# A change to a kernel

A Trainium2 kernel in raw Bass. Each change is traced through the code before it is run; then its result is given, and at the end why.

## The inputs

From the reference program:

~~~python
D_MODEL = 2048
BATCH = 1
SEQ = 512
DEPTH = 1
DEC_BATCH = 1
DEC_SEQ = 32
PAST_LEN = 128
CHUNK = 64
EPS = 1e-6
NEG = -1e30
GLA_HEADS = 4
GLA_DK = D_MODEL // 2 // GLA_HEADS
GLA_DV = D_MODEL // GLA_HEADS
GLA_GATE_RANK = 16
GLA_TAU = 16.0
SWA_HEADS = 16
SWA_KV_HEADS = 4
SWA_GROUP = SWA_HEADS // SWA_KV_HEADS
SWA_HEAD_DIM = 64
SWA_WINDOW = 128
SWA_BACK_CHUNKS = SWA_WINDOW // CHUNK
N_MEM = 256
MEM_HEADS = 4
MEM_HEAD_DIM = 256
REL_BUCKETS = 32
REL_MAX_DIST = 128
PEER_HEADS = 8
PEER_N_KEYS = 128
PEER_N_EXPERTS = PEER_N_KEYS * PEER_N_KEYS
PEER_QDIM = 256
PEER_TOPK = 16
PEER_BLOCK = 128
IN_SIZES = (GLA_HEADS * GLA_DK, GLA_HEADS * GLA_DK, GLA_HEADS * GLA_DV, GLA_HEADS * GLA_DV, GLA_GATE_RANK,
            SWA_HEADS * SWA_HEAD_DIM, SWA_KV_HEADS * SWA_HEAD_DIM, SWA_KV_HEADS * SWA_HEAD_DIM,
            MEM_HEADS * MEM_HEAD_DIM, 3 * D_MODEL)
IN_TOTAL = sum(IN_SIZES)
kernel_name = 'hybrid_stream_gla_swa_mem_peer'
~~~

The reference program's inputs, by name, type and shape:

~~~text
x_prompt: float32 [1, 512, 2048]
x_sample: float32 [1, 32, 2048]
mem_prompt: float32 [1, 256, 2048]
cache_mem_k: float32 [1, 1, 256, 4, 256]
cache_mem_v: float32 [1, 1, 256, 4, 256]
cache_swa_k: float32 [1, 1, 128, 4, 64]
cache_swa_v: float32 [1, 1, 128, 4, 64]
state_gla: float32 [1, 1, 4, 256, 512]
g_mix: float32 [1, 2048]
w_in: float32 [1, 2048, 14864]
w_gla_a2: float32 [1, 16, 1024]
b_gla_a: float32 [1, 1024]
g_gla_o: float32 [1, 512]
w_gla_o: float32 [1, 2048, 2048]
swa_sinks: float32 [1, 16]
w_swa_o: float32 [1, 1024, 2048]
g_mem: float32 [1, 2048]
w_mem_kv: float32 [1, 2048, 2048]
w_mem_o: float32 [1, 1024, 2048]
w_out: float32 [1, 2048, 2048]
rel_table: float32 [32, 16]
g_ffn: float32 [1, 2048]
w_peer_q: float32 [1, 2048, 2048]
g_peer_q: float32 [1, 256]
peer_keys: float32 [1, 8, 2, 128, 128]
peer_u: float32 [1, 16384, 2048]
peer_v: float32 [1, 16384, 2048]
g_final: float32 [2048]
~~~

## The kernel

This version passes the check below. Parts that the changes do not touch are left out, as marked.

~~~python
import math
from contextlib import ExitStack
import numpy as np
import concourse.bass as bass
from concourse import mybir
F32 = mybir.dt.float32
F32R = mybir.dt.float32r
U32 = mybir.dt.uint32
BF16 = mybir.dt.bfloat16
ALU = mybir.AluOpType
ACT = mybir.ActivationFunctionType
AX_X = mybir.AxisListType.X
P = 128
D_MODEL = 2048
KD = D_MODEL // P
SEQ, DEC_SEQ = 512, 32
T = SEQ + DEC_SEQ
HALF = T // 2
HALVES = ((0, HALF), (HALF, HALF))
N_MEM = 256
EPS = 1e-6
CHUNK = 64
N_CHUNKS = SEQ // CHUNK
BLOCKS = [(c * CHUNK, CHUNK) for c in range(N_CHUNKS)] + [(SEQ, DEC_SEQ)]
GLA_HEADS, GLA_DK, GLA_DV, GLA_RANK, GLA_TAU = 4, 256, 512, 16, 16.0
SWA_HEADS, SWA_KV, SWA_GROUP, SWA_HD, SWA_WINDOW = 16, 4, 4, 64, 128
BAND = SWA_WINDOW + CHUNK
MEM_HEADS, MEM_HD = 4, 256
REL_BUCKETS, REL_MAX_DIST = 32, 128
PEER_HEADS, N_KEYS, PEER_HD, TOPK = 8, 128, 256, 16
# ... lines 31 to 38 left out
TD = 416
SPARSE = T - TD
SLOTS = PEER_HEADS * TOPK
VSET = 4
# ... lines 43 to 79 left out
LOWEST = -3.0e38
C_IDENT, C_ONES, C_IOTA, C_TRI = 0, 128, 256, 384
# ... lines 82 to 85 left out
G_MIX, G_MEM, G_FFN, G_FINAL, G_GLA, G_PEER, G_ALL = 0, 16, 32, 48, 64, 68, 70
class Steps:
    def __init__(self, sem, names, ahead=()):
        self.sem, self.names, self.next, self.ahead = sem, list(names), 0, list(ahead)
        self.first = list(ahead)
    def did(self, name):
        if self.first:
            assert self.first[0] == name, (self.first, name)
            self.first.pop(0)
            return self.sem, 1
        assert self.names[self.next] == name, (self.names[self.next], name)
        self.next = (self.next + 1) % len(self.names)
        return self.sem, 1
    def skip(self, *names):
        for name in names:
            self.did(name)
    def at(self, name, turn=0):
        if name in self.ahead:
            if isinstance(turn, int) and turn == 0:
                return self.ahead.index(name) + 1
            turn = turn - 1
        return turn * len(self.names) + (self.names.index(name) + len(self.ahead) + 1)
def needed(value):
    return not isinstance(value, int) or value > 0
WAITED = {}
def held(engine):
    engine.sem_inc(WAITED[0], 1)
# ... lines 113 to 124 left out
class Core:
    def __init__(self, nc, ctx, io):
        self.nc, self.io = nc, io
        self.ps = ctx.enter_context(nc.psum_tensor("ps", [P, 8, 512], F32))
# ... lines 129 to 131 left out
        self.const = ctx.enter_context(nc.sbuf_tensor("const_sb", [P, C_ALL], F32))
        self.gain = ctx.enter_context(nc.sbuf_tensor("gain_sb", [P, G_ALL], F32))
        sem = lambda name: ctx.enter_context(nc.semaphore(name))
# ... lines 135 to 145 left out
        self.ones = self.const[:, C_ONES:C_ONES + P]
        self.eps = self.const[:, C_EPS:C_EPS + 1]
    def sem(self, name):
        return self.ctx.enter_context(self.nc.semaphore(name))
# ... lines 150 to 215 left out
    def acc_view(self, buf, rows=P):
        return self.ps[0:rows, 2 * buf:2 * buf + 2, 0:HALF]
def halves_of(x):
    return x.rearrange("p (h t) -> p h t", h=2)
def parts(x, k, halves=HALVES):
    return [x[:, k, t0:t0 + n] for t0, n in halves]
class Norm:
    def __init__(self, core, ctx, name, x, n_chunks, n, gain_at, hi, lo, bank, x_ready, x_value=16, sb=None):
        nc = core.nc
        sb = sb or (lambda s, shape: ctx.enter_context(nc.sbuf_tensor(f"{name}_{s}", shape, F32)))
        self.core, self.x, self.n_chunks, self.n, self.gain_at = core, x, n_chunks, n, gain_at
        self.hi, self.lo = hi, lo
        self.sq, self.std, self.rstd = sb("sq", [P, 2, n]), sb("std", [P, n]), sb("rstd", [P, n])
# ... lines 229 to 250 left out
    def root(self, act):
        act.wait_ge(self.sq_used, self.n_chunks)
        act.activation(self.std[:, :].rearrange("p (h t) -> p h t", h=2), self.sum_view, ACT.Sqrt,
                       bias=self.core.eps, scale=1.0 / (self.n_chunks * P)).then_inc(self.std_ready, 1)
# ... lines 255 to 264 left out
        for out, (t0, n) in zip(self.sum, self.halves):
# ... lines 266 to 270 left out
    def invert(self, dve):
        dve.wait_ge(self.std_ready, 1)
        dve.reciprocal(self.rstd[:, :], self.std[:, :]).then_inc(self.rstd_ready, 1)
    def scale(self, dve, out=None):
# ... lines 275 to 297 left out
    def __init__(self, core, name, hi, lo, at, func, to, pieces=2):
        self.core, self.hi, self.lo, self.at, self.func, self.to = core, hi, lo, at, func, to
# ... lines 300 to 304 left out
        after = n if after is None else after
# ... lines 306 to 308 left out
        before = lambda k: (lo_ready[0], lo_ready[1] + k // lo_ready[2] + 1) if lo_ready else None
# ... lines 310 to 337 left out
def stage_memory_kv(core, h_hi, h_lo, kv, kv_stored):
    nc, io = core.nc, core.io
    FOUR, SQUARES, X_SUM, X_SCALE, POOL_FIRST = 4, 3, 6, 7, RING
    with ExitStack() as ctx:
        sb = lambda name, shape, dt=F32: ctx.enter_context(nc.sbuf_tensor(f"mem_{name}", shape, dt))
        x = sb("x", [P, KD, N_MEM])
        hi, lo = sb("hi", [P, KD, N_MEM], F32R), sb("lo", [P, KD, N_MEM], F32R)
        squares, std, rstd = sb("squares", [P, N_MEM]), sb("std", [P, N_MEM]), sb("rstd", [P, N_MEM])
        x_part, x_squares, x_std = sb("x_part", [P, 2 * FOUR, T]), sb("x_squares", [P, T]), sb("x_std", [P, T])
        sem = lambda name: core.sem(f"mem_{name}")
# ... lines 348 to 354 left out
        core.spare = (x_hi_ready, KD)
# ... lines 356 to 360 left out
        sq = lambda k: x[:, k, :]
# ... lines 362 to 368 left out
        def _(sp):
            part = lambda n: slice(FOUR * n, FOUR * n + FOUR)
# ... lines 371 to 406 left out
        def _(act):
# ... lines 408 to 425 left out
            for b in range(MEM_BLOCKS):
                for piece in range(2):
# ... lines 428 to 434 left out
                    if piece == 0:
                        for k in x_squares_of(b):
                            square_x(k)
                        if b == X_SCALE:
                            act.wait_ge(sum_ready, 2)
                            act.activation(halves_of(x_std[:, :]), x_total, ACT.Sqrt, bias=core.eps,
                                           scale=1.0 / D_MODEL).then_inc(std_ready, 1)
# ... lines 442 to 446 left out
                if b == 0:
                    act.wait_ge(core.const_loaded, 16)
                    act.wait_ge(sum_ready, 1)
                    act.activation(std[:, :], total, ACT.Sqrt, bias=core.eps,
                                   scale=1.0 / D_MODEL).then_inc(std_ready, 1)
# ... lines 452 to 504 left out
class Winograd:
# ... lines 506 to 514 left out
    def __init__(self, core, hi, lo, rows, at, t_hi, t_lo, sums, pairs_done=None):
        self.core, self.hi, self.lo, self.rows, self.at = core, hi, lo, rows, at
# ... lines 517 to 643 left out
    def result(self, dve, name, n, stored):
        first, rest = slice(0, HALF), slice(HALF, T)
        m0, m1 = 2 * (n % 2), 2 * (n % 2) + 1
        part = lambda m, t: self.rows[m][:, t]
        bank = lambda p: self.core.ps[:, p, 0:HALF]
        to, a, p, after = {
            "u2": (part(m0, rest), part(m0, first), 4, None), "u3": (part(m1, first), part(m0, rest), 0, "u2"),
            "u4": (part(m0, rest), part(m0, rest), 1, "u3"), "c22": (part(m1, rest), part(m1, first), 1, "u3"),
            "c21": (part(m1, first), part(m1, first), 2, "c22"), "c11": (part(m0, first), part(m0, first), 5, "u2"),
            "c12": (part(m0, rest), part(m0, rest), 6, "u4")}[name]
# ... lines 654 to 766 left out
        core.shift = 7 * PAIRS - 4 * PAIRS
def stage_gla(core, later, rows_out, second):
    nc, io = core.nc, core.io
    KC, VC = GLA_DK // P, GLA_DV // P
    NP = SEQ // P
    PAIRS = [(n * P, P) for n in range(NP)] + [(SEQ, DEC_SEQ)]
    ps, ident = core.ps, core.ident
    with ExitStack() as ctx:
        sb = lambda name, shape: ctx.enter_context(nc.sbuf_tensor(f"gla_sb_{name}", shape, F32))
        a_low, a2, bias = second.a_low, second.a2, second.bias
# ... lines 777 to 792 left out
        ssq, std, inv = sb("ssq", [P, NP + 1]), sb("std", [P, NP + 1]), sb("inv", [P, NP + 1])
# ... lines 794 to 812 left out
        pe_s = Steps(core.sem("gla_pe"), ["z"] + units + ["att", "att_s"]
                     + [s + b for b in blocks for s in ("new", "o")] + ["new_s", "o_s", "turned"])
        act_s = Steps(core.sem("gla_act"), ["abs0", "abs1", "exp", "log", "v0", "v1", "e_pos", "e_neg", "e_rest", "v2", "v3", "v4"]
                      + units[NP + 1:] + [s + b for b in blocks for s in ("sq", "std", "o")]
                      + ["sq_s", "std_s", "o_s", "silu"])
        dve_s = Steps(core.sem("gla_dve"), ["min1", "min0", "loga", "cum0", "cum1", "rest", "rest_s", "decay",
# ... lines 819 to 839 left out
        def _(sp):
            def head(h):
                before = h - 1
                if needed(h):
# ... lines 844 to 849 left out
                    sp.dma_start(bias[:, :], cols(io["gla_bias"], KC, h)).then_inc(small_loaded, 16)
# ... lines 851 to 1007 left out
        def _(act):
# ... lines 1009 to 1011 left out
            def head(h):
# ... lines 1013 to 1017 left out
                for c in range(KC):
                    if c:
                        act.wait_ge(dve_s.sem, dve_s.at("min1", h))
                    act.activation(halves_of(z_abs[:, c, :]), core.acc_view(c), ACT.Abs,
                                   bias=bias[:, c:c + 1]).then_inc(*act_s.did(f"abs{c}"))
                act.wait_ge(act_s.sem, act_s.at("abs1", h))
                held(act)
                act.activation(z_exp[:, :, :], z_abs[:, :, :], ACT.Exp, scale=-1.0).then_inc(*act_s.did("exp"))
                act.wait_ge(act_s.sem, act_s.at("exp", h))
                held(act)
                act.activation(z_log[:, :, :], z_exp[:, :, :], ACT.Ln, bias=1.0).then_inc(*act_s.did("log"))
                side.scalar(act, at_z[0])
                def copy_values(b):
# ... lines 1031 to 1033 left out
                    act.activation(v_tok[0:w, b, :], ps[0:w, bank_of[f"v{b}"], :], ACT.Copy).then_inc(*act_s.did(f"v{b}"))
# ... lines 1035 to 1039 left out
                act.activation(e_pos[:, :, :], cum[:, :, :], ACT.Exp, scale=1.0 / GLA_TAU).then_inc(*act_s.did("e_pos"))
                act.activation(e_neg[:, :, :], cum[:, :, :], ACT.Exp, scale=-1.0 / GLA_TAU).then_inc(*act_s.did("e_neg"))
                act.wait_ge(dve_s.sem, dve_s.at("rest_s", h))
                held(act)
                act.activation(e_rest[:, :, :], rest[:, :, :], ACT.Exp, scale=1.0 / GLA_TAU).then_inc(*act_s.did("e_rest"))
# ... lines 1045 to 1050 left out
                for name in units[NP + 1:]:
# ... lines 1052 to 1055 left out
                    act.activation(k_tok[0:w, 2 * n:2 * n + n_b, :],
                                             ps[0:w, bank_of[name], 0:n_b * GLA_DK].rearrange("p (b k) -> p b k", b=n_b),
                                             ACT.Copy).then_inc(*act_s.did(name))
                place("att", h)
                for b, (t0, w) in enumerate(PAIRS):
# ... lines 1061 to 1063 left out
                    act.activation(squares[0:w, 0, 0:GLA_DV], o, ACT.Square,
                                   accum_out=ssq[0:w, b:b + 1]).then_inc(*act_s.did(name_of("sq", b)))
                    act.wait_ge(act_s.sem, act_s.at(name_of("sq", b), h))
                    held(act)
                    act.activation(std[0:w, b:b + 1], ssq[0:w, b:b + 1], ACT.Sqrt, bias=core.eps[0:w],
                                   scale=1.0 / GLA_DV).then_inc(*act_s.did(name_of("std", b)))
                    act.wait_ge(dve_s.sem, dve_s.at(name_of("inv", b), h))
                    held(act)
                    act.activation(o_tok[0:w, b, :], o, ACT.Copy,
                                   scale=inv[0:w, b:b + 1]).then_inc(*act_s.did(name_of("o", b)))
# ... lines 1074 to 1095 left out
        def _(dve):
            def head(h):
# ... lines 1098 to 1116 left out
                for name, t0, n_b, w in (("rest", 0, N_CHUNKS, CHUNK), ("rest_s", SEQ, 1, DEC_SEQ)):
                    split_in = lambda x: x[:, :, t0:t0 + n_b * w].rearrange("p c (b t) -> p (c b) t", b=n_b) \
                        if n_b == 1 else x[:, :, t0:t0 + n_b * w].rearrange("p c (b t) -> p c b t", b=n_b)
                    last = split_in(cum)[..., w - 1:w]
# ... lines 1121 to 1198 left out
                for c in range(VC):
                    gain = core.gain[:, G_GLA + c:G_GLA + c + 1]
                    dve.scalar_tensor_tensor(out[:, c, SEQ:T], ps[:, 5, c * DEC_SEQ:(c + 1) * DEC_SEQ], gain,
                                             silu[:, c, SEQ:T], ALU.mult, ALU.mult)
                    last = dve.scalar_tensor_tensor(out[:, c, 0:SEQ], ps[:, c, 0:SEQ], gain,
                                                    silu[:, c, 0:SEQ], ALU.mult, ALU.mult)
                last.then_inc(*dve_s.did("out"))
            def invert(b, h):
                w = PAIRS[b][1]
                dve.wait_ge(act_s.sem, act_s.at(name_of("std", b), h))
                held(dve)
                dve.reciprocal(inv[0:w, b:b + 1], std[0:w, b:b + 1]).then_inc(*dve_s.did(name_of("inv", b)))
# ... lines 1211 to 1224 left out
        sb = lambda name, shape: ctx.enter_context(nc.sbuf_tensor(f"ma_sb_{name}0", shape, F32))
# ... lines 1226 to 1238 left out
def stage_swa(core, later, rows_out, memory_head):
    nc, io = core.nc, core.io
    ps, ident = core.ps, core.ident
    NB = len(BLOCKS)
    N_REL = BAND + CHUNK - 1
    with ExitStack() as ctx:
        sb = lambda name, shape: ctx.enter_context(nc.sbuf_tensor(f"swa_sb_{name}", shape, F32))
        table, buckets = sb("table", [REL_BUCKETS, SWA_HEADS]), sb("buckets", [REL_BUCKETS, N_REL])
        rows = sb("rows", [SWA_HEADS, N_REL])
        bias = sb("bias", [P, SWA_KV * 2, BAND])
# ... lines 1249 to 1261 left out
        sem = lambda name: core.sem(f"swa_{name}")
# ... lines 1263 to 1277 left out
        pe_s = Steps(sem("pe"), pe_names + [f"o{NB - 1}"])
        act_s = Steps(sem("act"), act_names + [f"o{NB - 1}"])
        dve_s = Steps(sem("dve"), dve_names + [f"inv{NB - 1}", f"pn{NB - 1}"], ["cleared"])
# ... lines 1281 to 1346 left out
        def _(pe):
# ... lines 1348 to 1355 left out
            def scores(u, g):
# ... lines 1357 to 1432 left out
        def _(act):
# ... lines 1434 to 1450 left out
            def copy_out(u, g):
# ... lines 1452 to 1457 left out
                act.activation(o[:, :, t0:t0 + w],
                                         ps[0:SWA_HD, 4 + u % 2, 0:SWA_GROUP * w].rearrange("d (h t) -> d h t", t=w),
                                         ACT.Copy).then_inc(*act_s.did(f"o{u}"))
            def head(g):
# ... lines 1462 to 1465 left out
                act.activation(v_tok[0:CHUNK, full, :], ps[0:CHUNK, 4, full * SWA_HD:N_CHUNKS * SWA_HD],
                               ACT.Copy).then_inc(*act_s.did("v0"))
                act.wait_ge(pe_s.sem, pe_s.at("v1", g))
                act.activation(v_tok[0:DEC_SEQ, N_CHUNKS, :], ps[0:DEC_SEQ, 5, 0:SWA_HD], ACT.Copy).then_inc(*act_s.did("v1"))
# ... lines 1470 to 1484 left out
            act.activation(rows[:, :], ps[0:SWA_HEADS, 4, 0:N_REL], ACT.Copy).then_inc(rows_copied, 1)
# ... lines 1486 to 1491 left out
        def _(dve):
# ... lines 1493 to 1501 left out
            def masked(u, g):
# ... lines 1503 to 1512 left out
                keys = b[:, :, BAND - n_keys:BAND] if u < N_CHUNKS else b[:, :, 0:n_keys]
                dve.scalar_tensor_tensor(
                    s[0:n_rows, u % 2, :, 1:1 + n_keys],
                    ps[0:n_rows, u % 2, :].rearrange("r (pair k) -> r pair k", pair=2)[:, :, 0:n_keys],
                    SWA_HD ** -0.5, keys, ALU.mult, ALU.add).then_inc(*dve_s.did(f"s{u}"))
# ... lines 1518 to 1521 left out
            def normed(u, g):
# ... lines 1523 to 1544 left out
def stage_memory(core, later, rows_out, side, first):
    nc, io = core.nc, core.io
    ps, ident = core.ps, core.ident
    TILES = [(t0, P) for t0 in range(0, SEQ, P)] + [(SEQ, DEC_SEQ)]
    NT, KC, MC = len(TILES), MEM_HD // P, N_MEM // P
    SIDE_AT = 2
    with ExitStack() as ctx:
        sb = lambda name, shape: ctx.enter_context(nc.sbuf_tensor(f"ma_sb_{name}", shape, F32))
# ... lines 1553 to 1560 left out
        sem = lambda name: core.sem(f"ma_{name}")
# ... lines 1562 to 1572 left out
        pe_s = Steps(sem("pe"), pe_names + [f"o{NT - 1}"])
        act_s = Steps(sem("act"), act_names + [f"o{NT - 1}"])
        dve_s = Steps(sem("dve"), dve_names)
        beside = lambda h: LATER_MEM * h + (LATER_START + LATER_SWA * SWA_KV)
        block = ctx.enter_context(nc.Block())
        scale = MEM_HD ** -0.5
# ... lines 1579 to 1592 left out
        def _(sp):
            at = lambda h: AT_LATER_MEM + 2 * LATER_MEM * h
            for h in range(MEM_HEADS):
# ... lines 1596 to 1598 left out
                if h == 0:
# ... lines 1600 to 1603 left out
                    sp.dma_start(side.bias[:, :], io["gla_bias"][:, 0:KC]).then_inc(side.small_loaded, 16)
# ... lines 1605 to 1608 left out
        def _(pe):
            def scores(u, h):
# ... lines 1611 to 1614 left out
                keys = (k if u < NT - 1 else cache_k)[h % 2]
# ... lines 1616 to 1669 left out
        def _(act):
            def exps(u, h):
# ... lines 1672 to 1676 left out
                act.activation(p[0:n, u % 2, :], ps[0:n, u % 2, 0:N_MEM], ACT.Exp,
                                         bias=neg_max[0:n, u % 2:u % 2 + 1], scale=scale,
                                         accum_out=total[0:n, u % 2:u % 2 + 1]).then_inc(*act_s.did(f"e{u}"))
            def copy_transposed(u, h):
# ... lines 1681 to 1683 left out
                act.activation(p_t[:, u % 2, 0:MC * n], ps[:, 2 + u % 2, 0:MC * n], ACT.Copy).then_inc(*act_s.did(f"t{u}"))
            def copy_out(u, h):
# ... lines 1686 to 1690 left out
                act.activation(o[:, 0:KC, t0:t0 + n],
                                         ps[:, 4 + u % 2, 0:KC * n].rearrange("p (c t) -> p c t", c=KC), ACT.Copy).then_inc(*act_s.did(f"o{u}"))
            def head(h):
                act.wait_ge(pe_s.sem, pe_s.at("v", h))
                act.activation(v_tok[:, :, :], ps[:, 4, :].rearrange("p (m d) -> p m d", m=MC), ACT.Copy).then_inc(*act_s.did("v"))
# ... lines 1696 to 1713 left out
        def _(dve):
# ... lines 1715 to 1725 left out
            def normed(u, h):
# ... lines 1727 to 1751 left out
class Rows:
    def __init__(self, core, ctx):
        self.rows = ctx.enter_context(core.nc.sbuf_tensor("rows_out", [P, 4, T], F32))
# ... lines 1755 to 1766 left out
        self.bias = right("bias", [P, GLA_DK // P])
# ... lines 1768 to 1781 left out
        at = self.group(g)
# ... lines 1783 to 1785 left out
class SplitLoad:
    REST = ((BR_AHEAD, 12), (12, KD))
    def __init__(self, core, name, first, second, source):
        self.core, self.ahead, self.loaded = core, core.br_loaded, [core.sem(f"{name}_loaded{s}") for s in range(len(self.REST))]
# ... lines 1790 to 1803 left out
    def scalar(self, act):
        for k in range(KD):
# ... lines 1806 to 1813 left out
            act.activation(self.hi(k), self.lo(k).bitcast(F32), ACT.Copy).then_inc(self.hi_ready, 1)
# ... lines 1815 to 1819 left out
def stage_merge(core, merged_hi, merged_lo, terms):
    nc, io = core.nc, core.io
    with ExitStack() as ctx:
        ctx.enter_context(nc.sbuf_tensor("br_hi_place", [P, KD, T], F32R))
        lo = ctx.enter_context(nc.sbuf_tensor("br_lo", [P, KD, T], F32R))
        gate, other = terms[:, 0:3, :], terms[:, 3:5, :]
        part = ctx.enter_context(nc.sbuf_tensor("br_part", [P, 2, T], F32))
# ... lines 1827 to 1829 left out
        dve_s = Steps(core.sem("br_dve"), ["y1", "y2", "part", "y0", "sum", "rest"])
# ... lines 1831 to 1855 left out
        def _(act):
# ... lines 1857 to 1860 left out
            def load_next(j, b):
                if j + 1 < KD:
                    act.wait_ge(dve_s.sem, dve_s.at("part" if b == 2 else f"y{b}", j))
# ... lines 1864 to 1872 left out
            for j in range(KD):
# ... lines 1874 to 1880 left out
                act.activation(halves_of(merged_hi[:, j, :]), core.acc_view(j % 2), ACT.Copy).then_inc(split, 1)
# ... lines 1882 to 1884 left out
        def _(dve):
            load.vector(dve)
            for j in range(KD):
                acc, y1, terms = core.acc_view(j % 2), core.acc_view(2 + j % 2), halves_of(part[:, j % 2, :])
# ... lines 1889 to 1892 left out
                dve.tensor_tensor(y1, halves_of(other[:, 0, :]), halves_of(gate[:, 1, :]),
# ... lines 1894 to 1898 left out
                dve.tensor_tensor(terms, y1, halves_of(other[:, 1, :]), ALU.add).then_inc(*dve_s.did("part"))
                dve.wait_ge(opened, 3 * j + 3)
                dve.wait_ge(core.piece_used, 2 * j + (AT_GLA_OUT + 2))
                dve.tensor_tensor(acc, acc, halves_of(gate[:, 0, :]), ALU.mult).then_inc(*dve_s.did("y0"))
# ... lines 1903 to 1905 left out
                dve.tensor_tensor(halves_of(merged_lo[:, j, :]), acc, halves_of(merged_hi[:, j, :].bitcast(F32)),
                                  ALU.subtract).then_inc(*dve_s.did("rest"))
def stage_output_and_query(core, hi, lo):
# ... lines 1909 to 1911 left out
    with ExitStack() as ctx:
# ... lines 1913 to 1932 left out
        squares, squares_sum = core.acc_view(2), norm.tmp[:, 0, :]
# ... lines 1934 to 1944 left out
        def _(pe):
            def out_blocks(q):
                for u in range(2):
                    b = 2 * q + u
                    if needed(b - 1):
# ... lines 1950 to 1958 left out
            for out, (t0, n) in zip(norm.sum, norm.halves):
                pe.matmul(out, core.ones, squares_sum[:, t0:t0 + n], start=True, stop=False)
            pe.wait_ge(norm.sq_ready, KD)
            for out, (t0, n) in zip(norm.sum, norm.halves):
                mm = pe.matmul(out, core.ones, norm.sq[:, (KD - 1) % 2, t0:t0 + n], start=False, stop=True)
# ... lines 1964 to 1994 left out
        def _(act):
            for k in range(KD):
# ... lines 1997 to 1999 left out
                act.activation(norm.sq[:, k % 2, :], x[:, k, :], ACT.Square).then_inc(norm.sq_ready, 1)
# ... lines 2001 to 2003 left out
            def single(b):
# ... lines 2005 to 2008 left out
                act.activation(halves_of(stage[u]), core.acc_view(b % 2), ACT.Copy).then_inc(out_ready, 1)
# ... lines 2010 to 2034 left out
        def _(dve):
            def add_square(k):
                dve.wait_ge(norm.sq_ready, k + 1)
                square = halves_of(norm.sq[:, k % 2, :])
# ... lines 2039 to 2042 left out
                dve.tensor_tensor(halves_of(squares_sum) if k == KD - 2 else squares, squares, square,
                                  ALU.add).then_inc(norm.sq_used, 1)
            dve.wait_ge(x_loaded, 16)
            for b in range(KD):
                dve.wait_ge(core.piece_used, AT_OUT + 2 * b + 2)
                held(dve)
                dve.tensor_tensor(halves_of(x[:, b, :]), core.acc_view(b % 2), halves_of(x[:, b, :]),
# ... lines 2050 to 2057 left out
TILES = [(0, P), (P, P), (2 * P, P), (TD, SPARSE), (3 * P, TD - 3 * P)]
NT = len(TILES)
SPARSE_TILE, SHORT = 3, TD - 3 * P
class Up:
    def __init__(self, core, ctx, hi, lo):
        self.core, self.hi, self.lo = core, hi, lo
# ... lines 2064 to 2066 left out
    def piece(self, pe, n, phase, piece):
        if piece == 0 and needed(n - 1):
# ... lines 2069 to 2077 left out
    def scalar(self, act, pair, parity):
        n = 2 * pair + parity
        if needed(pair):
# ... lines 2081 to 2088 left out
class Sparse:
    def __init__(self, core, ctx):
        nc = core.nc
        sb = lambda name, shape, dt=F32: ctx.enter_context(nc.sbuf_tensor(f"sp_{name}", shape, dt))
        self.core = core
# ... lines 2094 to 2106 left out
    def gather(self, pool, table, buf, s, used):
        if needed(s - GATHERS + 1):
# ... lines 2109 to 2126 left out
            dve.tensor_scalar(self.token_rows, buf[:, 0, :], c, None, ALU.mult).then_inc(self.summed, 1)
            return
        dve.wait_ge(self.summed, s)
        dve.scalar_tensor_tensor(self.token_rows, buf[:, s % GATHERS, :], c, self.token_rows, ALU.mult,
                                 ALU.add).then_inc(self.summed, 1)
def stage_select(core, up, sparse):
    nc, io = core.nc, core.io
    ps = core.ps
    KC = PEER_HD // P
# ... lines 2136 to 2144 stand in the diff
        cand, cand2 = sb("cand", [P, NT, K2]), sb("cand2", [P, NT, K2])
        best, best_i = sb("best", [P, NT, TOPK]), sb("best_i", [P, NT, TOPK], U32)
        rank_i, rank = sb("rank_i", [P, 2, NT, TOPK], U32), sb("rank", [P, 2, NT, TOPK])
        hot = sb("hot", [P, 2, NT, K2])
        over, e = sb("over", [P, NT, TOPK]), sb("e", [P, NT, TOPK])
        total, inv = sb("total", [P, NT]), sb("inv", [P, NT])
        chosen = sb("chosen", [P, NT, 3, SLOTS])
        turned = sparse.turned
        sem = lambda name: core.sem(f"sel_{name}")
# ... lines 2154 to 2165 stand in the diff
        def _(sp):
            core.load_pieces(sp, AT_UP + RING, AT_UP_GATES + RING)
        @block.gpsimd
        def _(pool):
            core.split_pieces(pool, AT_UP + AHEAD, AT_UP_GATES + AHEAD)
        @block.tensor
        def _(pe):
# ... lines 2173 to 2195 stand in the diff
                    up.tensor(pe, UP_HEAD * h + (UP_FIRST + n), n)
                if not last:
                    sums(h + 1)
                for n in range(2, UP_HEAD):
                    up.tensor(pe, UP_HEAD * h + (UP_FIRST + n), n)
                if not last:
                    scores(h + 1)
            up.tensor(pe, 0, 0)
            sums(0)
            up.tensor(pe, 1, 1)
            scores(0)
            rounds(pe, PEER_HEADS - 1, head)
            head(PEER_HEADS - 1, last=True)
            pe.wait_ge(dve_s.sem, dve_s.at("gate", PEER_HEADS - 1) - normed)
            pe.wait_ge(act_s.sem, act_s.at("sc_s", PEER_HEADS - 1))
            for c in range(3):
                for tile, (t0, n) in enumerate(TILES):
                    if tile != SPARSE_TILE:
                        mm = pe.transpose(ps[:, c, t0:t0 + n], chosen[0:n, tile, c, :], core.ident[0:n, 0:n])
            mm.then_inc(t_ready, 1)
        @block.scalar
        def _(act):
            act.wait_ge(cleared, 1)
            def load(h):
                act.dma_start(q[:, :, :], io_rows(io["peer_q"], KC, h)).then_inc(q_loaded, 16)
                act.dma_start(keys[:, :, :], row(io["keys"], h)).then_inc(keys_loaded, 16)
            def square(h):
# ... lines 2223 to 2244 stand in the diff
                up.scalar(act, pair, 0)
                if not last:
                    square(h + 1)
                up.scalar(act, pair, 1)
                if not last:
                    root(h + 1)
                up.scalar(act, pair + 1, 0)
                act.wait_ge(dve_s.sem, dve_s.at("over", h) - (normed if last else 0))
                held(act)
                act.activation(e[:, :, :], over[:, :, :], ACT.Exp).then_inc(*(
                    (act_s.sem, 1) if last else act_s.did("e")))
# ... lines 2256 to 2258 left out
                act.wait_ge(store, value)
            load(0)
            square(0)
            root(0)
            up.scalar(act, 0, 0)
            up.scalar(act, 0, 1)
            rounds(act, PEER_HEADS - 1, head)
            head(PEER_HEADS - 1, last=True)
            act.wait_ge(t_ready, 1)
# ... lines 2268 to 2288 stand in the diff
                dve.wait_ge(act_s.sem, act_s.at("sc_s", h))
                held(dve)
                for i in units:
                    ins = dve.max(t2(top, i)[:, 0:8], sc[:, i, :])
                ins.then_inc(*dve_s.did("max1"))
                dve.wait_ge(dve_s.sem, dve_s.at("max1", h))
                held(dve)
                for i in units:
                    ins = dve.max_index(t2(top_i, i)[:, 0:8], t2(top, i)[:, 0:8], sc[:, i, :])
                ins.then_inc(*dve_s.did("idx1"))
                for i in units:
                    ins = dve.match_replace(work[:, i, :], t2(top, i)[:, 0:8], sc[:, i, :], LOWEST)
                ins.then_inc(*dve_s.did("rep"))
                dve.wait_ge(dve_s.sem, dve_s.at("rep", h))
                held(dve)
                for i in units:
                    ins = dve.max(t2(top, i)[:, 8:16], work[:, i, :])
                ins.then_inc(*dve_s.did("max2"))
                dve.wait_ge(dve_s.sem, dve_s.at("max2", h))
                held(dve)
                for i in units:
# ... lines 2310 to 2318 stand in the diff
                                            top[:, :, 1, :].unsqueeze(2).to_broadcast(shape), ALU.add).then_inc(*dve_s.did("cand"))
                dve.wait_ge(dve_s.sem, at_step("cand"))
                held(dve)
                for n in range(NT):
                    ins = dve.max(best[:, n, 0:8], cand[:, n, :])
                ins.then_inc(*dve_s.did("bmax1"))
                dve.wait_ge(dve_s.sem, at_step("bmax1"))
                held(dve)
                for n in range(NT):
                    ins = dve.max_index(best_i[:, n, 0:8], best[:, n, 0:8], cand[:, n, :])
                ins.then_inc(*dve_s.did("bidx1"))
                for n in range(NT):
                    ins = dve.match_replace(cand2[:, n, :], best[:, n, 0:8], cand[:, n, :], LOWEST)
                ins.then_inc(*dve_s.did("brep"))
                dve.wait_ge(dve_s.sem, at_step("brep"))
                held(dve)
                for n in range(NT):
                    ins = dve.max(best[:, n, 8:16], cand2[:, n, :])
                ins.then_inc(*dve_s.did("bmax2"))
                dve.wait_ge(dve_s.sem, at_step("bmax2"))
                held(dve)
                for n in range(NT):
                    ins = dve.max_index(best_i[:, n, 8:16], best[:, n, 8:16], cand2[:, n, :])
                ins.then_inc(*dve_s.did("bidx2"))
# ... lines 2343 to 2350 left out
                if needed(h):
# ... lines 2352 to 2357 left out
                grid = lambda part: hot[:, part].rearrange("p n (k i) -> p n k i", i=TOPK)
                for part in range(2):
                    dve.tensor_tensor(grid(part), rank[:, part].unsqueeze(3).to_broadcast(shape),
                                                iota16.unsqueeze(1).unsqueeze(1).to_broadcast(shape), ALU.is_equal).then_inc(*dve_s.did(f"hot{part}"))
                dve.wait_ge(dve_s.sem, at_step("hot1"))
                held(dve)
                for part in range(2):
                    dve.tensor_tensor(grid(part), grid(part),
                                                top_f[:, :, part, :].unsqueeze(2).to_broadcast(shape), ALU.mult).then_inc(*dve_s.did(f"val{part}"))
                dve.wait_ge(dve_s.sem, at_step("val1"))
                held(dve)
                at = lambda c: chosen[:, :, c, TOPK * h:TOPK * (h + 1)] if isinstance(h, int) else \
                    chosen[:, :, c, bass.ds(TOPK * h, TOPK)]
                for part in range(2):
                    dve.tensor_reduce(at(part), grid(part), AX_X, ALU.add).then_inc(*dve_s.did(f"id{part}"))
                dve.wait_ge(act_s.sem, act_s.at("e", h) - (2 if last else 0))
                held(dve)
                dve.tensor_reduce(total[:, :], e[:, :, :], AX_X, ALU.add).then_inc(*dve_s.did("total"))
                dve.wait_ge(dve_s.sem, at_step("total"))
                held(dve)
                dve.reciprocal(inv[:, :], total[:, :]).then_inc(*dve_s.did("inv"))
                dve.wait_ge(dve_s.sem, at_step("inv"))
# ... lines 2380 to 2386 stand in the diff
            dve.scalar_tensor_tensor(sparse.expert[:, :], chosen[:, SPARSE_TILE, 0, :], float(N_KEYS),
                                     chosen[:, SPARSE_TILE, 1, :], ALU.mult, ALU.add)
            dve.tensor_copy(sparse.weight[:, :], chosen[:, SPARSE_TILE, 2, :])
def stage_gates(core, up, sparse, hi, lo):
    nc, io = core.nc, core.io
    ps = core.ps
    GROUP, BANKS = 4, 2
    STEPS = G_TILE // GROUP
    WEIGHT_STEPS = 6
    UP_AFTER = [(0,), (1, 2), (3,), (4, 5), (6,), (7, 8), (9,), (10, 11)]
    DOTS_AFTER = [1, 1, 1, 2, 1, 1, 1, 2]
    with ExitStack() as ctx:
        sb = lambda name, shape, dt=F32: ctx.enter_context(nc.sbuf_tensor(f"g_sb_{name}", shape, dt))
        cols = sb("cols", [P, BANKS, GROUP, N_KEYS], BF16)
        thirds = sb("thirds", [P, BANKS, GROUP, 3, N_KEYS], BF16)
        part = [core.const[:, C_TRI:C_TRI + TD], sparse.first_up[:, VSET - 1, :], sparse.turned[:, 2, :]]
        free = core.const[:, C_TRI + TD:C_TRI + TD + GROUP * N_KEYS // 2].bitcast(BF16)
        rows, rounded = free.rearrange("p (t c) -> p t c", t=GROUP), free[:, 0:TD]
        g = sb("g", [P, 2, N_KEYS, G_TILE])
        ident_r = sb("ident", [P, P], F32R)
        buf = sb("u_rows", [P, GATHERS, D_MODEL])
        sem = lambda name: core.sem(f"g_{name}")
# ... lines 2409 to 2412 left out
        iota = core.const[:, C_IOTA:C_IOTA + N_KEYS]
# ... lines 2414 to 2417 left out
        def _(pool):
            s = 0
            for n, i in enumerate(range(AT_UP_GATES + AHEAD, AT_DOWN + AHEAD)):
# ... lines 2421 to 2428 left out
        def _(pe):
# ... lines 2430 to 2435 left out
            def tile(q):
# ... lines 2437 to 2439 left out
                for n in range(STEPS):
# ... lines 2441 to 2445 left out
                    if needed(group - 1):
                        pe.wait_ge(copied, group - 1)
                    held(pe)
                    for t in range(GROUP):
                        for third in range(3):
                            mm = pe.matmul(ps[:, 4 + n % 2, t * N_KEYS:(t + 1) * N_KEYS], thirds[:, n % 2, t, third, :],
# ... lines 2452 to 2457 left out
        def _(dve):
            s = 0
            for third in range(2):
                if third:
                    dve.wait_ge(hot, WEIGHT_STEPS // 2)
                dve.tensor_copy(rounded, part[2]).then_inc(hot, 1)
                dve.wait_ge(hot, WEIGHT_STEPS // 2 * third + 1)
                dve.tensor_copy(part[third], rounded).then_inc(hot, 1)
                dve.tensor_tensor(part[2], part[2], rounded, ALU.subtract).then_inc(hot, 1)
            dve.wait_ge(hot, WEIGHT_STEPS)
            for group in range(TD // GROUP):
                if needed(group - 1):
                    dve.wait_ge(product, group - 1)
                for c, one_hot in ((1, cols[:, group % 2, :, :]), (0, rows)):
# ... lines 2472 to 2474 left out
                    dve.tensor_tensor(one_hot, iota.unsqueeze(1).to_broadcast([P, GROUP, N_KEYS]),
                                      at.unsqueeze(2).to_broadcast([P, GROUP, N_KEYS]), ALU.is_equal).then_inc(hot, 1)
# ... lines 2477 to 2484 left out
        def _(act):
            act.activation(ident_r[:, :], core.ident, ACT.Copy).then_inc(ident_ready, 1)
            up_rows = io["up"].rearrange("b p t -> p b t")
            act.dma_start(sparse.first_up[:, 0:VSET - 1, :], up_rows[:, 0:VSET - 1, :]).then_inc(sparse.first_up_loaded, 16)
            def scale(group):
                act.wait_ge(hot, 2 * group + (WEIGHT_STEPS + 2))
                for t in range(GROUP):
                    token = GROUP * group + t
                    for third in range(3):
                        ins = act.activation(thirds[:, group % 2, t, third, :], rows[:, t, :], ACT.Copy,
                                             scale=part[third][:, token:token + 1])
                ins.then_inc(scaled, 1)
            scale(0)
            for q in range(G_TILES):
                parity = q % 2
                if needed(q // 2):
                    act.wait_ge(stored[parity], 16 * (q // 2))
                for n in range(STEPS):
                    group = STEPS * q + n
                    if group + 1 < TD // GROUP:
                        scale(group + 1)
                    act.wait_ge(product, group + 1)
                    at = GROUP * n
                    act.activation(g[:, parity, :, at:at + GROUP].rearrange("p c t -> p t c"),
                                   ps[:, 4 + n % 2, :].rearrange("p (t c) -> p t c", t=GROUP), ACT.Copy
                                   ).then_inc(copied, 1)
                    if n == STEPS - 1:
                        act.wait_ge(copied, STEPS * (q + 1))
                        act.dma_start(io["gate"][q], g[:, parity, :, :]).then_inc(stored[parity], 16)
                        act.activation(sparse.first_gate[:, q, :].rearrange("p (c t) -> p c t", t=G_TILE),
                                       g[:, parity, 0:VSET, :], ACT.Copy).then_inc(sparse.first_gate_copied, 1)
# ... lines 2516 to 2522 left out
def stage_experts(core, sparse, up_blocks):
    nc, io = core.nc, core.io
    ps = core.ps
# ... lines 2526 to 2529 left out
    WEIGH_AT = {j: (c,) for c, j in enumerate((0, 2, 4, 6))}
    REST_AT = {j: (c,) for c, j in enumerate((8, 9, 11, 12))}
    FIRST_WEIGH_AT = {j: (c,) for c, j in enumerate((8, 9, 10, 11))}
    FIRST_REST_AT = {j: (c,) for c, j in enumerate((10, 11, 12, 13))}
    with ExitStack() as ctx:
        sb = lambda name, shape, dt=F32: ctx.enter_context(nc.sbuf_tensor(f"ex_{name}", shape, dt))
# ... lines 2536 to 2542 left out
        sem = lambda name: core.sem(f"ex_{name}")
        summed_or_turned = sem("summed_or_turned")
        out_stored, pool_scaled = sem("stored"), sem("pool_scaled")
        rstd = core.acc_view(1)
# ... lines 2547 to 2551 left out
        norm = Norm(core, ctx, "last", y, KD, T, G_FINAL, None, None, 0, added,
# ... lines 2553 to 2559 left out
        def _(sp):
            for parity in range(2):
                sp.wait_ge(sparse.gates_stored[parity], 16 * ((G_TILES + 1 - parity) // 2))
                sp.wait_ge(up_blocks.stored[parity], 16 * (N_KEYS // 2))
# ... lines 2564 to 2572 left out
        def _(pool):
# ... lines 2574 to 2585 left out
            for k in range(POOL_SCALED):
                pool.tensor_tensor(y[:, k, :], y[:, k, :], norm.rstd[:, :], ALU.mult).then_inc(pool_scaled, 1)
        @block.tensor
        def _(pe):
# ... lines 2590 to 2621 left out
            for out, (t0, n) in zip(norm.sum, norm.halves):
                pe.matmul(out, core.ones, squares[:, t0:t0 + n], start=True, stop=False)
            pe.wait_ge(norm.sq_ready, KD)
            for out, (t0, n) in zip(norm.sum, norm.halves):
                mm = pe.matmul(out, core.ones, norm.sq[:, (KD - 1) % 2, t0:t0 + n], start=False, stop=True)
            mm.then_inc(summed_or_turned, 1)
        @block.scalar
        def _(act):
            def load_terms(G):
                parity = G % 2
                if needed(G - 1):
# ... lines 2633 to 2638 left out
            for G in range(N_SETS):
                for c in range(VSET):
                    s = VSET * (G % 2) + c
                    act.wait_ge(weighed, VSET * G + c + 1)
                    if needed(G - 1):
                        act.wait_ge(core.piece_used, down_at(G - 1))
                    act.activation(c_hi[:, s, :], c_all[:, c, :], ACT.Copy).then_inc(hi_done, 1)
                if G == 0:
                    for parity in range(2):
                        act.wait_ge(sparse.gates_stored[parity], 16 * ((G_TILES + 1 - parity) // 2))
                        act.wait_ge(up_blocks.stored[parity], 16 * (N_KEYS // 2))
# ... lines 2650 to 2655 left out
                if G == SPARSE_SETS + 1:
                    act.wait_ge(sparse.summed, SLOTS)
                    act.activation(buf[:, 0, :], sparse.token_rows, ACT.Copy).then_inc(copied_by_act, 1)
            act.activation(norm.std[:, 0:1], core.eps, ACT.Sqrt)
            for k in range(KD):
                norm.square(act, k)
                if k < POOL_SCALED:
                    act.wait_ge(norm.sq_ready, k + 1)
                    act.activation(y[:, k, :], y[:, k, :], ACT.Copy, scale=core.gain[:, G_FINAL + k:G_FINAL + k + 1]
                                   ).then_inc(copied_by_act, 1)
            act.wait_ge(summed_or_turned, 2)
            act.activation(halves_of(norm.std[:, :]), norm.sum_view, ACT.Sqrt, bias=core.eps,
                           scale=1.0 / D_MODEL).then_inc(norm.std_ready, 1)
            act.wait_ge(norm.rstd_ready, 1)
            act.activation(rstd, halves_of(norm.rstd[:, :]), ACT.Copy).then_inc(copied_by_act, 1)
# ... lines 2671 to 2675 left out
        def _(dve):
# ... lines 2677 to 2741 left out
            dve.reciprocal(norm.rstd[:, :], norm.std[:, :]).then_inc(norm.rstd_ready, 1)
# ... lines 2743 to 2766 left out
def stage_peer(core):
    with ExitStack() as kept:
        sparse = Sparse(core, kept)
        with ExitStack() as ctx:
# ... lines 2771 to 2775 left out
            sparse.turned = ctx.enter_context(core.nc.sbuf_tensor("sp_turned", [P, 3, TD], F32))
# ... lines 2777 to 2796 left out
        core = Core(nc, ctx, io)
# ... lines 2798 to 2805 left out
def weight_pieces(w_mem_kv, w_in, w_gla_o, w_swa_o, w_mem_o, w_out, w_peer_q, peer_u, peer_v):
# ... lines 2807 to 2809 left out
    gq, gk, gv, gr, ga, sq, sk, sv, mq, gates = np.split(w_in, np.cumsum(sizes)[:-1], axis=1)
# ... lines 2811 to 2897 left out
~~~

## The check

Each version is built for the chip and then run in the instruction-level simulator with its race detector on. The run must end, and the outputs must be finite and agree with the reference within bounds. A version can fail by a data race, a semaphore race, a deadlock, NaN or inf, wrong values, a read of memory that it has not written, or a refusal by the build. The simulator fills memory that was never written with NaN and refuses most reads of bytes that still belong to an earlier tile. The race detector takes semaphore waits and drains, with what follows from them, as order. Queue order serves between TensorE's matmuls and transposes, except in the row-tile case below; on another engine it does not order a compute instruction's write after an earlier compute instruction's read, whatever the distance. It also counts as data races, when nothing orders them, two engines on one PSUM bank and 32-partition quadrant, reads included; two matmuls from different row tiles of one tiling mode into one bank and quadrant; and two Pool instructions in which different Q7 cores both read or both write the same 16 partitions, the cores being counted from each operand's start partition. A wait on an engine's compute instruction covers its earlier compute instructions. Most reads of SBUF or PSUM bytes last written under another tensor's name are refused, padding included.

## Change 1, to the kernel above

~~~diff
--- before.py
+++ after.py
@@ -2136,9 +2136,9 @@
     K2 = TOPK * TOPK
     with ExitStack() as ctx:
         sb = lambda name, shape, dt=F32: ctx.enter_context(nc.sbuf_tensor(f"sel_sb_{name}", shape, dt))
-        q, qn, sq = sb("q", [P, KC, T]), sb("qn", [P, KC, T]), sb("sq", [P, KC, T])
-        std, rstd = sb("std", [P, T]), sb("rstd", [P, T])
-        keys = sb("keys", [P, 2, N_KEYS])
+        q, sq = sb("q", [P, KC, T]), sb("sq", [P, KC, T])
+        std, rstd = sb("std", [P, NT]), sb("rstd", [P, NT])
+        keys, scaled_keys = sb("keys", [P, 2, N_KEYS]), sb("scaled_keys", [P, 2, N_KEYS])
         sc = sb("sc", [P, 2 * NT, N_KEYS])
         work = sb("work", [P, 2 * NT, N_KEYS])
         top, top_i, top_f = sb("top", [P, NT, 2, TOPK]), sb("top_i", [P, NT, 2, TOPK], U32), sb("top_f", [P, NT, 2, TOPK])
@@ -2154,12 +2154,12 @@
         q_loaded, keys_loaded, cleared = sem("q_loaded"), sem("keys_loaded"), sem("cleared")
         t_ready = sem("t_ready")
         pe_s = Steps(sem("pe"), ["sum", "scores"])
-        act_s = Steps(sem("act"), ["sc", "sc_s", "sq", "std", "e"], ["sq", "std"])
-        dve_s = Steps(sem("dve"), ["max1", "idx1", "rep", "max2", "idx2", "rstd", "qn0", "qn1", "cand", "bmax1",
+        act_s = Steps(sem("act"), ["sc", "sc_s", "sq", "keys", "std", "e"], ["sq", "keys", "std"])
+        dve_s = Steps(sem("dve"), ["max1", "idx1", "rep", "max2", "idx2", "rstd", "cand", "bmax1",
                                    "bidx1", "brep", "bmax2", "bidx2", "row", "col", "rank", "top_f", "over",
                                    "hot0", "hot1", "val0", "val1", "id0", "id1", "total", "inv", "gate"],
-                      ["rstd", "qn0", "qn1"])
-        normed = 3
+                      ["rstd"])
+        normed = 1
         block = ctx.enter_context(nc.Block())
         iota16 = core.const[:, C_IOTA16:C_IOTA16 + TOPK]
         @block.sync
@@ -2173,23 +2173,22 @@
             def sums(h):
                 pe.wait_ge(act_s.sem, act_s.at("sq", h))
                 held(pe)
-                for c in range(KC):
-                    for j, (t0, n) in enumerate(HALVES):
-                        mm = pe.matmul(ps[:, j, 0:n], core.ones, sq[:, c, t0:t0 + n], start=(c == 0),
-                                       stop=(c == KC - 1))
+                for tile, (t0, n) in enumerate(TILES):
+                    for c in range(KC):
+                        mm = pe.matmul(ps[0:n, 0, tile:tile + 1], sq[:, c, t0:t0 + n], core.ones[:, 0:1],
+                                       start=(c == 0), stop=(c == KC - 1))
                 mm.then_inc(*pe_s.did("sum"))
             def scores(h):
-                pe.wait_ge(keys_loaded, 16 * (h + 1))
                 if needed(h):
                     pe.wait_ge(act_s.sem, act_s.at("sc_s", h - 1))
                     held(pe)
-                pe.wait_ge(dve_s.sem, dve_s.at("qn1", h))
+                pe.wait_ge(act_s.sem, act_s.at("keys", h))
                 held(pe)
                 for tile, (t0, n) in enumerate(TILES):
                     for part in range(2):
                         at = 256 * (tile % 2) + part * N_KEYS
-                        mm = pe.matmul(ps[0:n, 2 + tile // 2, at:at + N_KEYS], qn[:, part, t0:t0 + n],
-                                       keys[:, part, :], start=True, stop=True)
+                        mm = pe.matmul(ps[0:n, 2 + tile // 2, at:at + N_KEYS], q[:, part, t0:t0 + n],
+                                       scaled_keys[:, part, :], start=True, stop=True)
                 mm.then_inc(*pe_s.did("scores"))
             def head(h, last=False):
                 for n in range(2):
@@ -2223,22 +2222,31 @@
                 act.wait_ge(q_loaded, 16 * (h + 1))
                 held(act)
                 act.activation(sq[:, :, :], q[:, :, :], ACT.Square).then_inc(*act_s.did("sq"))
+                act.wait_ge(keys_loaded, 16 * (h + 1))
+                for part in range(2):
+                    ins = act.activation(scaled_keys[:, part, :], keys[:, part, :], ACT.Copy,
+                                         scale=core.gain[:, G_PEER + part:G_PEER + part + 1])
+                ins.then_inc(*act_s.did("keys"))
             def root(h):
                 act.wait_ge(pe_s.sem, pe_s.at("sum", h))
                 held(act)
-                act.activation(halves_of(std[:, :]), core.acc_view(0), ACT.Sqrt, bias=core.eps,
+                act.activation(std[:, 0:NT - 1], ps[:, 0, 0:NT - 1], ACT.Sqrt, bias=core.eps, scale=1.0 / PEER_HD)
+                act.activation(std[0:SHORT, NT - 1:NT], ps[0:SHORT, 0, NT - 1:NT], ACT.Sqrt, bias=core.eps[0:SHORT],
                                scale=1.0 / PEER_HD).then_inc(*act_s.did("std"))
             def head(h, last=False):
                 act.wait_ge(pe_s.sem, pe_s.at("scores", h))
                 if needed(h):
                     act.wait_ge(dve_s.sem, dve_s.at("rep", h - 1))
                 held(act)
-                act.activation(sc[:, 0:8, :],
-                               ps[:, 2:4, :].rearrange("p b (u k) -> p (b u) k", k=N_KEYS),
-                               ACT.Copy).then_inc(*act_s.did("sc"))
-                act.activation(sc[0:SHORT, 8:10, :],
-                               ps[0:SHORT, 4, 0:2 * N_KEYS].rearrange("p (u k) -> p u k", k=N_KEYS),
-                               ACT.Copy).then_inc(*act_s.did("sc_s"))
+                act.wait_ge(dve_s.sem, dve_s.at("rstd", h))
+                for tile, (_, n) in enumerate(TILES):
+                    at = 2 * N_KEYS * (tile % 2)
+                    ins = act.activation(sc[0:n, 2 * tile:2 * tile + 2, :],
+                                         ps[0:n, 2 + tile // 2, at:at + 2 * N_KEYS].rearrange("p (u k) -> p u k", k=N_KEYS),
+                                         ACT.Copy, scale=rstd[0:n, tile:tile + 1])
+                    if tile == NT - 2:
+                        ins.then_inc(*act_s.did("sc"))
+                ins.then_inc(*act_s.did("sc_s"))
                 pair = UP_HEAD // 2 * h + UP_FIRST // 2
                 if not last:
                     load(h + 1)
@@ -2268,21 +2276,14 @@
             act.activation(turned[:, :, :], ps[:, 0:3, 0:TD], ACT.Copy)
         @block.vector
         def _(dve):
+            dve.memset(std[:, :], 1.0)
             dve.memset(sc[:, 8:10, :], 0.0).then_inc(cleared, 1)
             units = range(2 * NT)
             t2 = lambda ap, i: ap[:, i // 2, i % 2, :]
-            def normalize(h):
+            def invert(h):
                 dve.wait_ge(act_s.sem, act_s.at("std", h))
-                if needed(h):
-                    dve.wait_ge(pe_s.sem, pe_s.at("scores", h - 1))
                 held(dve)
                 dve.reciprocal(rstd[:, :], std[:, :]).then_inc(*dve_s.did("rstd"))
-                dve.wait_ge(dve_s.sem, dve_s.at("rstd", h))
-                dve.wait_ge(q_loaded, 16 * (h + 1))
-                held(dve)
-                for c in range(KC):
-                    dve.scalar_tensor_tensor(qn[:, c, :], q[:, c, :], core.gain[:, G_PEER + c:G_PEER + c + 1],
-                                             rstd[:, :], ALU.mult, ALU.mult).then_inc(*dve_s.did(f"qn{c}"))
             def head(h, last=False):
                 at_step = lambda name: dve_s.at(name, h) - (
                     normed if last and name not in ("max1", "idx1", "rep", "max2", "idx2") else 0)
@@ -2310,9 +2311,9 @@
                     ins = dve.max_index(t2(top_i, i)[:, 8:16], t2(top, i)[:, 8:16], work[:, i, :])
                 ins.then_inc(*dve_s.did("idx2"))
                 if last:
-                    dve_s.skip("rstd", "qn0", "qn1")
+                    dve_s.skip("rstd")
                 else:
-                    normalize(h + 1)
+                    invert(h + 1)
                 shape = [P, NT, TOPK, TOPK]
                 dve.tensor_tensor(cand[:, :, :].rearrange("p n (i j) -> p n i j", j=TOPK),
                                             top[:, :, 0, :].unsqueeze(3).to_broadcast(shape),
@@ -2380,7 +2381,7 @@
                 held(dve)
                 dve.tensor_tensor(at(2), e[:, :, :], inv[:, :].unsqueeze(2).to_broadcast([P, NT, TOPK]),
                                             ALU.mult).then_inc(*dve_s.did("gate"))
-            normalize(0)
+            invert(0)
             rounds(dve, PEER_HEADS - 1, head)
             head(PEER_HEADS - 1, last=True)
             dve.wait_ge(dve_s.sem, dve_s.at("gate", PEER_HEADS - 1) - normed)
~~~

### Trace

1. Hunks in order.
   - Tensors: `qn` goes; `std` and `rstd` shrink to [P, NT] = [128, 5]; `scaled_keys` [P, 2, 128] is new.
   - Steps: `act_s` gains "keys" in its cycle and its ahead list; `dve_s` loses "qn0" and "qn1" in both; `normed` goes 3 to 1.
   - PE `sums`: sq becomes stationary and one ones column moves, into bank 0, columns 0 to 4. PE `scores`: waits on act "keys", reads `q` and `scaled_keys`.
   - ACT `square`: waits `keys_loaded`, writes `scaled_keys`. ACT `root`: two Sqrt calls. ACT `head`: waits dve "rstd", makes five scaled copies.
   - DVE: adds `memset(std)`; `normalize` becomes `invert`; the skip list shrinks to "rstd"; the opening call changes.

2. Arithmetic. Is the result the same function? Before: (q · gain · rstd) against keys. After: q against gain · keys, then rstd per token. The gain index `G_PEER + part` sits on partition d of part, as `G_PEER + c` did, and rstd now lies on the token partition, matching `sc[0:n, ...]`. The algebra agrees up to rounding.

3. PSUM in `sums`. TILES is (0,128), (128,128), (256,128), (416,128), (384,32). For tile 0, `ps[0:128, 0, 0:1]` gets c=0 with start and c=1 without. Tile 1 starts in column 1 of the same bank. Does that start spoil column 0? The Trainium skill's PSUM page says `first_mm` clears bits, not data, and group 0 is already closed. The last tile writes `ps[0:32, 0, 4:5]`, and `root` reads columns 0:4 on all partitions and 4:5 on 0:SHORT, with SHORT = 416-384 = 32. Every byte read is written. K is 128 throughout, so there is a single row tile.

4. Bank 0 reuse. `sums(h+1)` waits for act "sq"(h+1), which in the cycle comes after "std"(h). The second Sqrt carries that increment and the wait covers the first. Ordered.

5. `std` and `rstd`. Rows 32:128 of column 4 are read by the reciprocal: who writes them? `dve.memset(std[:, :], 1.0)` does, before the memset that increments `cleared`, and ACT waits `cleared` first. Does `root(h+1)` overwrite `std` while reciprocal h reads it? ACT's `head(h)` waits "rstd" at h before its copies, and `root(h+1)` follows in the same head. Does reciprocal h+1 overwrite `rstd` while the copies read? It waits for "std"(h+1), which comes after "sc_s"(h). Both hold for integer h.

6. Symbolic h in that new wait. "rstd" is in ahead; for a non-integer turn, `at` computes (h-1)·len + 5 + 1 + 1. With a cycle of 26 names that is -19 at h=0, whereas integer 0 gives 1. Whether `rounds` passes integer 0 first is in left-out lines. The `if needed(h)` tests in `head` are false only for integer 0, which suggests a peeled first trip. This stays a possible fault, not an established one.

7. `q`, `keys`, `scaled_keys`, `sq`. `load(h+1)` overwrites `q` and `keys` after ACT waited pe "scores"(h). That PE step waited act "keys"(h), so ACT's reads of q and keys are finished, and PE's reads of q finish with scores. `scaled_keys`(h+1) and `sq`(h+1) are written after the same wait. PE no longer waits `keys_loaded` or `q_loaded`, but act "keys"(h) follows ACT's waits on both at 16(h+1). These edges hold.

8. Operands. ACT copies read PSUM and SBUF with a [P,1] scale; the PE operands are fp32 in SBUF and the output is PSUM. The scale starts at partition 0. Nothing illegal appears.

9. DVE counts with `normed` = 1. Ahead adds 1 and the last head skips one name, "rstd". `at_step` subtracts `normed` for later names; ACT's "over" wait and PE's "gate" wait subtract `normed` too. For "over" in the last head, one missing increment is matched by one subtracted. Consistent.

10. ACT counts. Is there a matching correction for what ACT skips in the last head? With `last`, `square(h + 1)` and `root(h + 1)` are not called, so "sq", "keys" and "std" give no increments: three now, two before. The Exp then increments `(act_s.sem, 1) if last`. The DVE waits by an unchanged line outside all hunks: `dve.wait_ge(act_s.sem, act_s.at("e", h) - (2 if last else 0))`.

11. Numbers before the change. Cycle 5, ahead 2, h=7: `at("e", 7)` = 35 + 4 + 2 + 1 = 42, minus 2 is 40. Real increments: 2 ahead, 7·5 = 35, then sc, sc_s, e = 3, total 40. The wait is met exactly.

12. Numbers after. Cycle 6, ahead 3: `at("e", 7)` = 42 + 5 + 3 + 1 = 51, minus 2 is 49. Real increments: 3 + 7·6 = 45, then sc 46, sc_s 47, e 48. The semaphore stops at 48 and DVE wants 49. For earlier heads, h=0: 0 + 5 + 3 + 1 = 9 against 3 + 6 = 9, met. A middle head, h=3: 18 + 9 = 27 against 3 + 24 = 27, met.

13. Could anything later add the missing one? After the last head, ACT waits `t_ready`, which PE increments after its transposes. PE first waits for dve "gate" of the last head, and that lies behind DVE's "total", behind the stuck wait. The chain is closed: DVE on ACT, ACT on PE, PE on DVE. Lines 2256 to 2258 are left out, but in the old code the total of 40 needed no increment from them. PE's other wait, "sc_s" at 7, is 42 + 1 + 3 + 1 = 47, which is reached.

14. Weighing. The stuck wait in the last selection head occurs on every schedule. The negative wait of step 6 would be met earlier only if the unseen loop passes a symbolic zero. The remaining new edges are ordered. The forecast is a hang: DVE waits for 49 on the ACT step semaphore, which ends at 48.

Verdict before the run: it deadlocks (chance of passing: 2 in 100).

### Result

The version deadlocked.

~~~text
DeadlockException: Deadlock detected!
simulate(): machine quiescent with 6 timeline(s) still parked — deadlock:
  The program has branches, so an instruction said to be still to come may never run.
  Core 0: DVE is stuck at I-22952 (EventSemaphore, just before kernel.py:2376): sel_act (Sem229) is 48 and must be >= 49. Everything found on this core that adds to it has run; ACT I-22480 (Activation, kernel.py:2262) is the last in program order.
  Core 0: SP is stuck at I-22975 (EventSemaphore): barrier_Pool_Activation_PE_DVE_SP_release (Sem97) is 0 and must be >= 1. PL I-22978 (EventSemaphore, just before kernel.py:2111) would add 4, but comes 1 instruction after I-22977, where PL is stuck; 2 more instructions would add to it.
  Core 0: ACT is stuck at I-22506 (Activation, kernel.py:2276): sel_t_ready (Sem227) is 0 and must be >= 1. PE I-22149 (Matmult, kernel.py:2213) would add 1, but comes 12 instructions after I-22137, where PE is stuck.
  Core 0: PL is stuck at I-22977 (EventSemaphore): barrier_Pool_Activation_PE_DVE_SP_gather (Sem96) is 1 and must be >= 4. ACT I-22968 (Drain, just before kernel.py:2487) would add 1, but comes 2 instructions after I-22506, where ACT is stuck; 10 more instructions would add to it.
  Core 0: PE is stuck at I-22137 (EventSemaphore, just before kernel.py:2213): sel_dve (Sem230) is 205 and must be >= 208. DVE I-22953 (TensorReduce, kernel.py:2376) would add 1, but comes 1 instruction after I-22952, where DVE is stuck; 2 more instructions would add to it.
~~~

## Trying a fix

Steps 10 to 12 found it: `sel_act` is 48 where DVE must see 49, at the "e" wait whose `2 if last` predates the added "keys". The last head skips "sq", "keys" and "std", so the repair has to subtract three. PE's 205 against 208 only follows.

~~~diff
--- before.py
+++ after.py
@@ -2372,5 +2372,5 @@
                 for part in range(2):
                     dve.tensor_reduce(at(part), grid(part), AX_X, ALU.add).then_inc(*dve_s.did(f"id{part}"))
-                dve.wait_ge(act_s.sem, act_s.at("e", h) - (2 if last else 0))
+                dve.wait_ge(act_s.sem, act_s.at("e", h) - (3 if last else 0))
                 held(dve)
                 dve.tensor_reduce(total[:, :], e[:, :, :], AX_X, ALU.add).then_inc(*dve_s.did("total"))
~~~

The last wait becomes 51 - 3 = 48, exactly the count after the final Exp, so it is both reachable and late enough. DVE then adds "total", "inv" and "gate", taking `sel_dve` from 205 to PE's 208. Earlier heads keep their counts. What remains is a fault the deadlock may have hidden: altered rounding of the scores near a tie. That seems less likely than a pass. Chance of passing: 87 in 100.

The patched version passed the check.

The run confirms that the count was the fault and that the check reports no second one behind it; the patched version was not run on a chip. The patch cures: DVE still reads `e` only after the last Exp, with no order added and no part of the change given up. The score rounding and the "rstd" wait passed for these inputs and this schedule, which is no general proof. The printed lines show no other place to mend.

## Why change 1 failed

The deciding rule is arithmetic in the code: a hand-written correction in a step count must equal the number of increments that the shortened round leaves out ahead of the awaited step. Before the change the subtracted 2 matched the skipped "sq" and "std", so the wait ended on the Exp's own increment.

A chip would hang too (not run): the hang page of the Trainium skill lists an unsatisfiable semaphore wait as a usual cause.

The trace in hindsight. Steps 10 to 13 decided it, and their counts hold when recounted. The DVE cycle of 26 names gives 209 - 1 = 208 for the last "gate", as the message prints.

Step 6 rested on the left-out `rounds`, and said so. The patched version keeps that "rstd" wait unchanged and passed, so the possible fault is not reported in the simulator; the printed lines alone do not show why. The edges called ordered in steps 4, 5 and 7 also stand in the patched version. One clause of step 7 is wrong: PE cannot "no longer" wait for `q_loaded`, since the removed wait on it was DVE's, in `normalize`; PE's `scores` had waited only for `keys_loaded`. The edges of that step do not depend on this.

To carry over. When a step is added to a cyclic semaphore count, recount every hand-written correction for a shortened last round, unchanged lines outside the diff included, against the increments which that round really skips ahead of the awaited step.
